# A change to a kernel

A Trainium2 kernel in raw Bass. Each change is traced through the code before it is run; then its result is given, and at the end why.

## The inputs

From the reference program:

~~~python
D_MODEL = 1024
BATCH = 1
SEQ = 2048
DEPTH = 1
N_MIXERS = 2
NORM_EPS = 1e-6
GLA_HEADS = 4
GLA_DK = D_MODEL // 2
GLA_DV = D_MODEL
GLA_DK_HEAD = GLA_DK // GLA_HEADS
GLA_DV_HEAD = GLA_DV // GLA_HEADS
GLA_RANK = 16
GLA_TAU = 16.0
GLA_CHUNK = 64
GLA_IN = 2 * GLA_DK + GLA_DV + GLA_RANK + GLA_DV
DSW_HEADS = 16
DSW_HEAD_DIM = D_MODEL // DSW_HEADS
DSW_WIDTH = DSW_HEADS * DSW_HEAD_DIM
DSW_GROUPS = ((128, 1), (512, 4), (2048, 16))
N_GROUPS = len(DSW_GROUPS)
DSW_IN = N_GROUPS * 3 * DSW_WIDTH + DSW_WIDTH
REL_BUCKETS = 32
REL_MAX_DIST = 2048
D_MIX = D_MODEL
M_HEADS = 4
M_DH = 96
M_W = M_HEADS * M_DH
M_CHUNK = 64
M_CONV = 4
A_HEADS = 6
A_KV = 2
A_DH = 64
A_W = A_HEADS * A_DH
A_KVW = A_KV * A_DH
WINDOW = 128
S_HEADS = 4
S_DH = 64
S_W = S_HEADS * S_DH
S_BLOCK = 128
EPS = 1e-6
SPLITS = (M_W, M_W, M_HEADS, M_HEADS, M_W,
          A_W, A_KVW, A_KVW, A_W,
          S_W, S_W, S_W, S_W)
N_IN = int(sum(SPLITS))
_drawn_inputs = setup_inputs
def setup_inputs(seed=0):
    out = dict(first_inputs(seed))
    for name, value in second_inputs(seed + 1).items():
        if name != "x":
            out[name + "_2"] = value
    return out
def setup_inputs(seed=0):
    import zlib
    import numpy as np
    out = dict(_drawn_inputs(seed))
    spreads = {}
    factors = {'g_post_2': 4.102,
     'm_conv_b_2': 6.072,
     'm_b_i_2': 64.0,
     'm_b_f_2': 24.224,
     'm_norm_g_2': 5.266,
     'm_skip_2': 8.0,
     'a_sinks_2': 25.303}
    for name, (base, spread) in spreads.items():
        noise = np.random.default_rng([zlib.crc32(name.encode()), seed]).standard_normal(out[name].shape)
        drawn = base * np.exp(spread * noise) if base else spread * noise
        out[name] = __import__('jax').numpy.asarray(drawn.astype(out[name].dtype))
    for name, factor in factors.items():
        out[name] = (out[name] * factor).astype(out[name].dtype)
    return out
~~~

## The kernel

This version passes the check below. Parts that the changes do not touch are left out, as marked.

~~~python
from contextlib import ExitStack
import concourse.bass as bass
from concourse import mybir
ALU = mybir.AluOpType
ACT = mybir.ActivationFunctionType
AX = mybir.AxisListType
F32 = mybir.dt.float32
BF16 = mybir.dt.bfloat16
U32 = mybir.dt.uint32
P = 128
S = 2048
D = 1024
T = 128
# ... lines 14 to 27 left out
class Link:
    def __init__(self, eng, sem, base):
        self.eng, self.sem, self.base, self.n = eng, sem, base, 0
    def done(self, ins):
        self.n += 1
        ins.then_inc(self.sem, 1)
        self.eng.wait_ge(self.sem, self.base + self.n)
# ... lines 35 to 44 left out
def gla_phase(nc, x, c, ada_w, ada_b, ada_b_cols, norm_g, w_in, w_alpha, b_alpha, norm_h, w_out, final_g, x1,
              w_all, h_hi, h_lo, mod, all_in, w_2, c_2_row, w_mod_t, b_mod_2, g_pre_2, w2_hi, w2_lo):
    with ExitStack() as ctx:
        def sb(name, shape, dt=F32):
            return ctx.enter_context(nc.sbuf_tensor("g_" + name, shape, dt))
# ... lines 50 to 60 left out
        def carve(n):
            at = used[0]
            used[0] += n
            assert used[0] <= NS * GIN
            return arena[:, at:at + n]
        def carve3(a, b):
            return carve(a * b).rearrange("p (a b) -> p a b", a=a)
# ... lines 68 to 81 left out
        ident = sb("ident", [P, P])
# ... lines 83 to 101 left out
        banks = [ctx.enter_context(nc.psum_tensor(f"g_bank{b}", [P, 512], F32)) for b in range(8)]
        G0, G1, TR, A, O0, O1, KV0, KV1 = banks
# ... lines 104 to 121 left out
        def slot(j):
# ... lines 123 to 132 left out
        def _(sp):
            def wait(name, v):
                if not (isinstance(v, int) and v <= 0):
                    sp.wait_ge(s[name], v)
# ... lines 137 to 141 left out
            for n in range(NW):
# ... lines 143 to 152 left out
                if n == KB:
                    sp.dma_start(xs[:, 0, :], x[0, 0:T, :]).then_inc(x_in[0], 16)
                    for dst, src in small:
                        sp.dma_start(dst, src).then_inc(s["consts_in"], 16)
            def load_piece(j):
                if j >= N_SIDE:
                    return
                if splits(j):
                    rows, cs = w2_piece(split_no(j))
                    sp.dma_start(slot(j), w_2[rows, cs]).then_inc(piece_in[j % 2], 16)
# ... lines 163 to 217 left out
        def _(pool):
            pool.memset(ones[:], 1.0).then_inc(s["pool_pre"], 1)
            pool.memset(ident[:], 0.0).then_inc(s["pool_pre"], 1)
            pool.memset(scan_keep[:], 1.0).then_inc(s["pool_pre"], 1)
            pool.memset(causal_f[:], 1.0).then_inc(s["pool_pre"], 1)
            pool.memset(eps_col, EPS).then_inc(s["pool_pre"], 1)
            pool.memset(one_col, 1.0).then_inc(s["pool_pre"], 1)
            pool.memset(floor_col, FLOOR).then_inc(s["pool_pre"], 1)
            pool.wait_ge(s["pool_pre"], 7)
            pool.affine_select(out=ident[:], in_=ident[:], compare_op=ALU.not_equal, fill=1.0, base=0,
                               pattern=[[-1, P]], channel_multiplier=1).then_inc(s["pool_pre"], 1)
            pool.memset(scan_keep[:].rearrange("p (c t) -> p c t", t=CH)[:, :, 0:1], 0.0).then_inc(s["pool_pre"], 1)
            pool.affine_select(out=causal_f[:], in_=causal_f[:], compare_op=ALU.is_ge, fill=0.0, base=0,
                               pattern=[[1, T]], channel_multiplier=-1).then_inc(s["pool_pre"], 1)
            pool.wait_ge(s["pool_pre"], 10)
            for h in range(GH):
                ins = pool.tensor_copy(causal[:, h * T:(h + 1) * T], causal_f[:])
            ins.then_inc(s["consts_ready"], 1)
# ... lines 236 to 251 left out
        def _(act):
            def wait(name, v):
                if not (isinstance(v, int) and v <= 0):
                    act.wait_ge(s[name], v)
            pre = Link(act, s["act_pre"], 0)
            act.preload_act_table_set("natural_log_exp_and_others")
            act.wait_ge(s["consts_ready"], 1)
            act.wait_ge(s["c_in"], 16)
            act.activation(c_t, c_col, ACT.Exp, scale=-1.0).then_inc(s["c_silu"], 1)
            def x_stats(i, par, half, link, squares=r_sb):
# ... lines 262 to 265 left out
                act.activation(rsx, lnx, ACT.Exp, scale=-0.5).then_inc(s["x_stat"], 1)
            def h_high(i):
                act.wait_ge(s["hf_done"], 2 * (i + 1))
                wait("r_done", 2 * i)
                act.activation(h_hi[:].rearrange("p k t -> p (k t)"), xn[:], ACT.Copy).then_inc(s["h_hi_done"], 1)
            def y_tail(i, link):
# ... lines 272 to 275 left out
                act.activation(rsy, lny, ACT.Exp, scale=-0.5).then_inc(s["y_stat"], 1)
            def og_high(i):
                for n, bank in enumerate((TR, G1)):
                    act.wait_ge(s["ogT_done"], 2 * i + n + 1)
                    wait("y_done", 2 * i)
                    act.activation(og_hi[:, n * 512:(n + 1) * 512], bank[:], ACT.Copy).then_inc(s["og_hi_done"], 1)
            ACT_LINKS = 9
            def piece_highs(jobs):
                for j in jobs:
                    if splits(j):
# ... lines 286 to 289 left out
                        act.activation(piece_hi[:, p % 2, :], slot(j), ACT.Copy).then_inc(s["piece_high"], 1)
            def c2_silu():
# ... lines 292 to 295 left out
                act.activation(e2, e2, ACT.Exp, scale=-1.0, bias=floor_col).then_inc(s["c2_link"], 1)
# ... lines 297 to 299 left out
                act.activation(e2, e2, ACT.Exp, scale=-1.0).then_inc(s["c2_link"], 1)
            def tile(i, par, half, first=False, last=False):
# ... lines 302 to 304 left out
                act.activation(glr[:], A[:, 0:T], ACT.Copy).then_inc(s["glr_copied"], 1)
                act.wait_ge(s["q_done"], i + 1)
                wait("scores_in", 4 * i)
                act.activation(qT, G0[:], ACT.Copy).then_inc(s["q_copied"], 1)
# ... lines 309 to 313 left out
                act.activation(kT, G0[:], ACT.Copy).then_inc(s["k_copied"], 1)
# ... lines 315 to 318 left out
                act.activation(e_q, tmp, ACT.Exp, scale=1.0 / TAU).then_inc(s["exp_q_done"], 1)
                act.activation(e_k, tmp, ACT.Exp, scale=-1.0 / TAU).then_inc(s["exp_k_done"], 1)
                act.activation(e_l, e_l, ACT.Exp, scale=1.0 / TAU).then_inc(s["exp_l_done"], 1)
                wait("o_done", i)
                act.activation(e_b, lg, ACT.Exp, scale=1.0 / TAU).then_inc(s["exp_b_done"], 1)
                for n, bank in enumerate((G0, G1)):
                    act.wait_ge(s["v_done"], 2 * i + n + 1)
                    act.activation(v_sb[:, n * 512:(n + 1) * 512], bank[:], ACT.Copy).then_inc(s["v_copied"], 1)
# ... lines 327 to 335 left out
                act.activation(klT, TR[:], ACT.Copy).then_inc(s["klT_copied"], 1)
# ... lines 337 to 354 left out
                act.activation(rso, lno, ACT.Exp, scale=-0.5).then_inc(s["o_stat"], 1)
                act.wait_ge(s["silu_arg"], i + 1)
                act.activation(sg, sg, ACT.Exp).then_inc(s["silu_exp"], 1)
            for kb in range(KB):
                act.wait_ge(slot_in[(KB + kb) % NS], 16 * ((KB + kb) // NS + 1))
                act.activation(wi_hi[:, kb, :], stage[:, (KB + kb) % NS, :], ACT.Copy).then_inc(s["w_hi"], 1)
# ... lines 361 to 375 left out
        def _(dve):
            def wait(name, v):
                if not (isinstance(v, int) and v <= 0):
                    dve.wait_ge(s[name], v)
            pre = Link(dve, s["dve_pre"], 0)
            dve.wait_ge(s["consts_ready"], 1)
# ... lines 382 to 408 left out
            def pieces(jobs):
                for j in jobs:
# ... lines 411 to 414 left out
                    else:
# ... lines 416 to 418 left out
                        at = slot(j)[:, 0:512]
# ... lines 420 to 432 left out
            def h_low(i):
                dve.wait_ge(s["h_hi_done"], i + 1)
                dve.wait_ge(s["hf_done"], 2 * (i + 1))
                dve.tensor_tensor(h_lo[:].rearrange("p k t -> p (k t)"), xn[:],
                                  h_hi[:].rearrange("p k t -> p (k t)"), ALU.subtract).then_inc(s["h_lo_done"], 1)
# ... lines 438 to 456 left out
            DVE_LINKS = 4
# ... lines 458 to 467 left out
            def tile(i, par, first=False, last=False):
# ... lines 469 to 528 left out
                dve.scalar_tensor_tensor(sg, r_sb, 0.0, sg, ALU.min, ALU.subtract).then_inc(s["silu_arg"], 1)
# ... lines 530 to 541 left out
            def low(kb):
                dve.wait_ge(s["w_hi"], kb + 1)
                dve.tensor_tensor(wi_lo[:, kb, :], stage[:, (KB + kb) % NS, :], wi_hi[:, kb, :],
                                  ALU.subtract).then_inc(s["w_lo"], 1)
            def modulation():
                dve.wait_ge(s["consts_in"], 16 * 7)
# ... lines 548 to 574 left out
        def _(pe):
            def wait(name, v):
                if not (isinstance(v, int) and v <= 0):
                    pe.wait_ge(s[name], v)
# ... lines 579 to 592 left out
            pe.wait_ge(s["consts_ready"], 1)
# ... lines 594 to 703 left out
MH, MD = 4, 96
# ... lines 705 to 708 left out
AH, AKV, AD = 6, 2, 64
AG = AH // AKV
AW = AH * AD
WINDOW = 128
SH, SD = 4, 64
SW = SH * SD
FROW = 32
# ... lines 716 to 729 left out
SLOPES = [2.0 ** (-8.0 * (h + 1) / AH) for h in range(AH)]
def mix_phase(nc, x1, w_all, h_hi, h_lo, mod, all_in, g_pre, conv_w, conv_b, wq, wk, b_i, b_f, norm_h, skip, sinks,
              ym_d, ya_d, sq_d, sk_d, sv_d, sz_d, gate_d):
    with ExitStack() as ctx:
        def sb(name, shape, dt=F32):
            return ctx.enter_context(nc.sbuf_tensor("m_" + name, shape, dt))
# ... lines 736 to 739 left out
        def carve(n, dt=F32):
            at = used[0]
            used[0] += n if dt == F32 else n // 2
            assert used[0] <= SIZE, used[0]
            v = arena[:, at:used[0]]
            return v if dt == F32 else v.bitcast(dt)
        def carve3(a, b, dt=F32):
            return carve(a * b, dt).rearrange("p (a b) -> p a b", a=a)
        pT_hl = carve(2 * AH * 2 * T, BF16).rearrange("p (v n t) -> p v n t", v=2, n=2 * AH)
        z_sb, e_sb = [carve(1024) for _ in range(2)], carve(1024)
        u_sb = carve3(MB, T + TAPS - 1)
        cv, ec, cu, skc = (carve3(MB, T) for _ in range(4))
        ct = ec
        va, vw = carve3(MH, MD + 1), carve3(MH, MD + 1)
        qT, kT, k_tok = carve3(MH, T), carve3(MH, T), carve3(MH, MD)
        dx = carve3(MH, T)
        C_st = [carve3(MH, MD + 1) for _ in range(NC)]
# ... lines 757 to 764 stand in the diff
        ya_hl = carve(2 * AG * T, BF16).rearrange("p (s n) -> p s n", s=2)
        sqk, sv = carve(2 * SW), carve(SW)
        sqk_hl = carve(4 * SW, BF16).rearrange("p (s n) -> p s n", s=2)
        rows = carve(10 * T)[0:MH, :].rearrange("p (n t) -> p n t", n=10)
        li, fr, ft, b_r, g_r, m_r, wi_r, ws_r, nm_r, nM_r = (rows[:, n, :] for n in range(10))
        xs = carve3(2, D)
        xn = carve(D)
        bias = carve3(AH, 2 * T)
# ... lines 773 to 782 stand in the diff
        def col(n):
            at[0] += n
            assert at[0] <= 176
            return cols[:, at[0] - n:at[0]]
        gp_col, h_scale = col(8), col(8)
        eps_col, one_col, floor_col, ssx, lnx, rsx = (col(1) for _ in range(6))
        cw_col, cb_col, hn_col, sk_col = col(TAPS * MB), col(MB), col(MB), col(MB)
        bi_col, bf_col, m_0, m_1 = col(1), col(1), col(1), col(1)
        g_col, x_col, carry = col(MH), col(3 * MH), col(MH)
        w_col, s_col, n_col = x_col[:, 0:MH], x_col[:, MH:2 * MH], x_col[:, 2 * MH:3 * MH]
        dn, rd, ssh, lnh, rsh = col(MH), col(MH), col(MH), col(MH), col(MH)
# ... lines 794 to 800 stand in the diff
                 "qk_scores dx_arg dx_exp dx_done kv_done state_done sz_done sz_read inter_done intra_done "
# ... lines 802 to 808 stand in the diff
        SMALL = 8 + 2 * len(PIECES)
        block = ctx.enter_context(nc.Block())
        def by_head(bank):
            return bank[0:MD, :].rearrange("p (h t) -> p h t", h=MH)
        def by_block(bank):
            return bank[:, 0:MB * T].rearrange("p (b t) -> p b t", b=MB)
        def waiter(eng):
            def wait(name, v):
                if not (isinstance(v, int) and v <= 0):
                    eng.wait_ge(s[name], v)
# ... lines 819 to 823 left out
        def _(sp):
# ... lines 825 to 827 left out
            for n, (h, b) in enumerate(PIECES):
                at, end = max(h * MD, b * P), min((h + 1) * MD, (b + 1) * P)
                for dst, src in ((wq_sb, wq), (wk_sb, wk)):
                    small.append((dst[at - b * P:end - b * P, n, :], src[h, at - h * MD:end - h * MD, :]))
            assert len(small) == SMALL
            sp.wait_ge(s["w_zeroed"], 2)
            for dst, src in small:
                sp.dma_start(dst, src).then_inc(s["consts_in"], 16)
# ... lines 836 to 842 left out
            def tile(i, par, half, first, last):
# ... lines 844 to 846 left out
                if first:
                    sp.dma_start(gate_d.rearrange("(b p) -> p b", p=P), mod[:, 16:24], allow_slow_non_contiguous=True)\
                      .then_inc(s["gate_out"], 16)
# ... lines 850 to 852 left out
                for g in range(2):
                    ps = slice(g * SD, (g + 1) * SD)
# ... lines 855 to 874 left out
            sp.wait_ge(s["gate_out"], 16)
        @block.gpsimd
        def _(pool):
            wait = waiter(pool)
            n_pre = [0]
            def pre(ins):
                n_pre[0] += 1
                ins.then_inc(s["pool_pre"], 1)
                pool.wait_ge(s["pool_pre"], n_pre[0])
            for w in (wq_sb, wk_sb):
                pool.memset(w[:], 0.0).then_inc(s["w_zeroed"], 1)
            pre(pool.memset(ones[:], 1.0))
            pre(pool.memset(eps_col, EPS))
            pre(pool.memset(one_col, 1.0))
            pre(pool.memset(floor_col, FLOOR))
            pre(pool.memset(ident[:], 0.0))
# ... lines 891 to 902 stand in the diff
            for v in (u_sb, C_st[0], m_0):
                pool.memset(v, 0.0)
            pool.memset(va[:, :, MD:MD + 1], 1.0).then_inc(s["consts_ready"], 1)
            pool.wait_ge(s["consts_ready"], 1)
            pre(pool.iota(bias[:, 0, :], pattern=[[-1, 2 * T]], base=WINDOW, channel_multiplier=1,
                          allow_small_or_imprecise_dtypes=True))
            for n in reversed(range(AH)):
                pre(pool.tensor_scalar(bias[:, n, :], bias[:, 0, :], -SLOPES[n], None, ALU.mult))
            pre(pool.affine_select(out=bias, in_=bias, compare_op=ALU.is_ge, fill=MASKED, base=WINDOW,
                                   pattern=[[0, AH], [-1, 2 * T]], channel_multiplier=1))
            pool.affine_select(out=bias, in_=bias, compare_op=ALU.is_ge, fill=MASKED, base=-1,
                               pattern=[[0, AH], [1, 2 * T]], channel_multiplier=-1).then_inc(s["bias_ready"], 1)
            pool.wait_ge(s["consts_in"], 16 * SMALL)
# ... lines 916 to 922 left out
            def split_ym(i):
# ... lines 924 to 927 left out
                pool.tensor_tensor(ym_hl[:, 1], ym, ym_hl[:, 0], ALU.subtract).then_inc(s["ym_split"], 1)
            def split_ya(i):
                pool.wait_ge(s["ya_done"], i + 1)
                wait("ya_out", 16 * i)
                pool.tensor_tensor(ya_hl[:, 0], ya, ones[:].broadcast_to([P, AG * T]), ALU.mult).then_inc(s["ya_split"], 1)
                pool.wait_ge(s["ya_split"], 2 * i + 1)
                pool.tensor_tensor(ya_hl[:, 1], ya, ya_hl[:, 0], ALU.subtract).then_inc(s["ya_split"], 1)
            def tile(i, par, half, first, last):
# ... lines 936 to 954 left out
                slot = i % 3
# ... lines 956 to 958 left out
                pool.tensor_tensor(av_hl[:, 1, slot, :], av, av_hl[:, 0, slot, :], ALU.subtract).then_inc(s["av_lo"], 1)
# ... lines 960 to 967 left out
                pool.tensor_tensor(sqk_hl[:, 1], sqk, sqk_hl[:, 0], ALU.subtract).then_inc(s["sqk_split"], 1)
# ... lines 969 to 974 left out
        def _(act):
            wait = waiter(act)
            act.preload_act_table_set("natural_log_exp_and_others")
            def x_stats(i, par, half, link):
# ... lines 979 to 983 left out
                act.activation(rsx, lnx, ACT.Exp, scale=-0.5).then_inc(s["x_stat"], 1)
            def h_high(i):
                act.wait_ge(s["hf_done"], 2 * i)
                wait("sv_done", i)
                act.activation(h_hi[:].rearrange("p k t -> p (k t)"), xn, ACT.Copy).then_inc(s["h_hi_done"], 1)
            def gate_out(name, bank, n, at, i, par):
                act.wait_ge(s[name + "_done"], i + 1)
                act.activation(z_sb[par][0:n, at[0]:at[1]], bank[0:n, 0:at[1] - at[0]], ACT.Copy)
                act.activation(e_sb[0:n, at[0]:at[1]], bank[0:n, 0:at[1] - at[0]], ACT.Relu, bias=floor_col)\
                   .then_inc(s[name + "_read"], 1)
            ACT_LINKS = 11
            def p_high(i):
                for n, bank in enumerate((B3, B4, B5)):
# ... lines 997 to 999 left out
                    act.activation(pT_hl[:, 0, 4 * n:4 * n + 4, :].rearrange("p (h k) t -> p h k t", k=2)[:, :, k0:2],
                                   bank[:].rearrange("p (h k t) -> p h k t", h=2, k=2)[:, :, k0:2], ACT.Copy)\
                       .then_inc(s["p_hi"], 1)
            def tile(i, par, half, first, last):
# ... lines 1004 to 1006 left out
                act.activation(u_sb[:, :, TAPS - 1:], by_block(G0), ACT.Copy).then_inc(s["u_copied"], 1)
                act.wait_ge(s["gates_read"], i + 1)
                link.done(act.activation(ft, fr, ACT.Abs))
                link.done(act.activation(ft, ft, ACT.Exp, scale=-1.0))
                act.activation(ft, ft, ACT.Ln, bias=one_col[0:MH]).then_inc(s["gate_abs"], 1)
                wait("silu_done", i)
                wait("sz_out", 16 * (i - 1) if not first else 0)
# ... lines 1014 to 1021 stand in the diff
                wait("cu_done", i)
                link.done(act.activation(ec, cv, ACT.Relu, bias=floor_col))
                link.done(act.activation(ec, ec, ACT.Exp, scale=-1.0, bias=floor_col))
                link.done(act.activation(ec, ec, ACT.Ln, bias=one_col))
                act.activation(ec, ec, ACT.Exp, scale=-1.0).then_inc(s["conv_exp"], 1)
                act.wait_ge(s["tv_done"], i + 1)
                wait("av_lo", i)
                act.activation(va[:, :, 0:MD], G1[:, 0:MW].rearrange("p (h e) -> p h e", h=MH), ACT.Copy)
                act.activation(av, G1[:, MW:MW + AKV * AD], ACT.Copy).then_inc(s["tv_copied"], 1)
# ... lines 1031 to 1034 left out
                act.activation(g_col, TR[:, 0:MH], ACT.Copy)
                act.activation(x_col, TR[:, MH:4 * MH], ACT.Exp)
                act.activation(carry[0:MD], TR[0:MD, 4 * MH:5 * MH], ACT.Exp).then_inc(s["cols_exp"], 1)
                act.wait_ge(s["dx_arg"], i + 1)
                act.activation(dx, dx, ACT.Exp).then_inc(s["dx_exp"], 1)
                gate_out("az", G0, P, (384, 768), i, par)
                act.wait_ge(s["qk_done"], i + 1)
                act.activation(qT[0:MD], by_head(B3), ACT.Copy, scale=MD ** -0.5)
                act.activation(kT[0:MD], by_head(B4), ACT.Copy).then_inc(s["qk_copied"], 1)
                act.wait_ge(s["sqk_done"], i + 1)
                wait("sqk_split", 2 * i)
                act.activation(sqk[:, 0:SW], G1[:, 0:SW], ACT.Copy, scale=SD ** -0.5).then_inc(s["sqk_copied"], 1)
                act.activation(sqk[:, SW:2 * SW], G1[:, SW:2 * SW], ACT.Copy).then_inc(s["sqk_copied"], 1)
                gate_out("sz", G0, P, (768, 1024), i, par)
                act.wait_ge(s["sz_read"], i + 1)
                link.done(act.activation(e_sb, e_sb, ACT.Exp, scale=-1.0, bias=floor_col))
                link.done(act.activation(e_sb, e_sb, ACT.Ln, bias=one_col))
                act.activation(e_sb, e_sb, ACT.Exp, scale=-1.0).then_inc(s["silu_rec"], 1)
                act.wait_ge(s["sv_done"], i + 1)
                wait("sv_out", 16 * i)
                act.activation(sv, G1[:, 0:SW], ACT.Copy).then_inc(s["sv_copied"], 1)
# ... lines 1056 to 1058 left out
                for h in range(MH):
                    ins = act.activation(dx[:, h, 0:MD], hh[:, h, :], ACT.Square, accum_out=ssh[:, h:h + 1])
                link.done(ins)
                link.done(act.activation(lnh, ssh, ACT.Ln, scale=1.0 / MD, bias=eps_col))
                act.activation(rsh, lnh, ACT.Exp, scale=-0.5).then_inc(s["h_done"], 1)
                act.wait_ge(s["max_done"], i + 1)
                act.activation(es, es, ACT.Exp)
                for n in range(AH):
                    at = sc[:, n, T if first else 0:2 * T]
                    ins = act.activation(at, at, ACT.Exp, bias=ngm[:, n:n + 1], accum_out=sm[:, n:n + 1])
                ins.then_inc(s["p_done"], 1)
            act.wait_ge(s["consts_ready"], 1)
# ... lines 1071 to 1073 left out
        def _(dve):
# ... lines 1075 to 1079 left out
            def h_make(i):
                for n, bank in enumerate((TR, B5)):
                    dve.wait_ge(s["xT_done"], 2 * (i - 1) + n + 1)
                    for m in range(4):
                        kb = 4 * n + m
                        ins = dve.tensor_scalar(xn[:, kb * T:(kb + 1) * T], bank[:, m * T:(m + 1) * T],
                                                h_scale[:, kb:kb + 1], h_shift[:, kb:kb + 1], ALU.mult, ALU.add)
                    ins.then_inc(s["hf_done"], 1)
            def h_low(i):
                dve.wait_ge(s["h_hi_done"], i)
# ... lines 1090 to 1096 stand in the diff
                wait("ym_split", 2 * i)
                for b in range(MB):
                    ins = dve.scalar_tensor_tensor(ym[:, b, :], B7[:, b * T:(b + 1) * T], hn_col[:, b:b + 1],
                                                   skc[:, b, :], ALU.mult, ALU.add)
                ins.then_inc(s["ym_mid"], 1)
                dve.wait_ge(s["ym_mid"], i + 1)
# ... lines 1103 to 1105 left out
            def p_scale(i):
# ... lines 1107 to 1112 left out
                dve.tensor_tensor(sc[:, :, k0:2 * T], sc[:, :, k0:2 * T], rs_a.unsqueeze(2).broadcast_to([P, AH, 2 * T - k0]),
                                  ALU.mult).then_inc(s["p_scaled"], 1)
            def p_low(i):
                for n, bank in enumerate((B3, B4, B5)):
# ... lines 1117 to 1119 left out
                    dve.tensor_tensor(lo, bank[:].rearrange("p (h k t) -> p h k t", h=2, k=2)[:, :, k0:2], hi, ALU.subtract)\
                       .then_inc(s["p_lo"], 1)
            def window_out(i, par):
                dve.wait_ge(s["av_done"], i + 1)
                wait("ya_split", 2 * i)
                dve.tensor_tensor(ya, B6[:, 0:AG * T], z_sb[par][:, 384:768], ALU.mult).then_inc(s["ya_done"], 1)
            def tile(i, par, half, first, last):
                link = Link(dve, s["dve_link"], DVE_LINKS * i)
                dve.wait_ge(s["gates_done"], i + 1)
                dve.tensor_scalar(li, TR[0:MH, 0:T], bi_col[0:MH], None, ALU.add)
                dve.tensor_scalar(fr, TR[FROW:FROW + MH, 0:T], bf_col[0:MH], None, ALU.add).then_inc(s["gates_read"], 1)
# ... lines 1131 to 1134 left out
                wait("neg_max_done", i)
                link.done(dve.scalar_tensor_tensor(fr, fr, 0.0, ft, ALU.min, ALU.subtract))
                link.done(dve.tensor_tensor_scan(b_r, keep[:], fr, 0.0, ALU.mult, ALU.add))
                link.done(dve.tensor_tensor(g_r, li, b_r, ALU.subtract))
                m_old, m_new = (m_0, m_1) if par == 0 else (m_1, m_0)
                link.done(dve.tensor_tensor_scan(m_r, g_r, g_r, m_old[0:MH], ALU.max, ALU.max))
# ... lines 1141 to 1152 stand in the diff
                dve.wait_ge(s["conv_exp"], i + 1)
                wait("skc_done", i)
                wait("qk_done", i)
                dve.tensor_tensor(cu, cv, ec, ALU.mult).then_inc(s["cu_done"], 1)
                dve.wait_ge(s["cols_exp"], i + 1)
                dve.wait_ge(s["neg_max_done"], i + 1)
                wait("h_done", i)
                for h in range(MH):
                    ins = dve.scalar_tensor_tensor(dx[:, h, :], B7[:, h * T:(h + 1) * T], g_col[:, h:h + 1],
# ... lines 1162 to 1167 left out
                dve.tensor_tensor(vw, va, s_col.unsqueeze(2).broadcast_to([P, MH, MD + 1]), ALU.mult)\
# ... lines 1169 to 1172 left out
                dve.tensor_copy(k_tok, B5[:, 0:MW].rearrange("p (h e) -> p h e", h=MH)).then_inc(s["ktok_copied"], 1)
                dve.wait_ge(s["dx_exp"], i + 1)
                dve.wait_ge(s["qk_scores"], i + 1)
                dve.tensor_tensor(dx, B6[:].rearrange("p (h t) -> p h t", h=MH), dx, ALU.mult)\
# ... lines 1177 to 1201 left out
                if first:
                    dve.wait_ge(s["bias_ready"], 1)
# ... lines 1204 to 1217 left out
            dve.wait_ge(s["consts_ready"], 1)
            dve.wait_ge(s["consts_in"], 16 * SMALL)
            dve.scalar_tensor_tensor(h_scale, mod[:, 8:16], 1.0, gp_col, ALU.add, ALU.mult).then_inc(s["scale_ready"], 1)
            dve.wait_ge(s["scale_ready"], 1)
# ... lines 1222 to 1227 left out
        def _(pe):
# ... lines 1229 to 1247 left out
            pe.wait_ge(s["consts_ready"], 1)
# ... lines 1249 to 1260 left out
            def turn_p(i, first):
                pe.wait_ge(s["p_scaled"], i + 1)
                for n, bank in enumerate((B3, B4, B5)):
                    for k in range(4):
                        head, half = 2 * n + k // 2, k % 2
# ... lines 1266 to 1269 left out
            def p_times_v(i, first):
# ... lines 1271 to 1274 left out
                for n, (half, v, p) in enumerate(terms):
                    slot = (i if half else i - 1) % 3
# ... lines 1277 to 1282 left out
            def turn_h(i):
                pe.wait_ge(s["hh_done"], i + 1)
                flat = hh.rearrange("p h e -> p (h e)")
                for b in range(MB):
                    ins = pe.transpose(B7[:, b * T:(b + 1) * T], flat[:, b * P:(b + 1) * P], ident[:])
                ins.then_inc(s["hT_done"], 1)
            def tile(i, par, half, first, last):
# ... lines 1290 to 1292 left out
                cs = slice(C0["i"], C0["i"] + FROW + MH)
                mm3(TR[0:FROW + MH, 0:T], [(w_hi[:, kb, cs], w_lo[:, kb, cs], h_hi[:, kb, :], h_lo[:, kb, :])
                                           for kb in range(KB)], "gates_done")
                wait("hf_done", 2 * i)
                by_feature(G0, [(C0["u"] + b * P, P) for b in range(MB)], "u_done")
# ... lines 1298 to 1304 left out
                by_feature(G0, [(C0["aq"] + n * P, P) for n in range(AG + 1)], "aqk_done")
                if not first:
                    turn_p(i - 1, i == 1)
                    turn_h(i - 1)
                pe.wait_ge(s["mz_read"], i + 1)
                if first:
# ... lines 1311 to 1329 stand in the diff
                if first:
                    pe.wait_ge(s["consts_in"], 16 * SMALL)
                for n, (h, b) in enumerate(PIECES):
                    hs = slice(h * T, (h + 1) * T)
                    first_b, last_b = (h, b - 1) not in PIECES, (h, b + 1) not in PIECES
                    pe.matmul(B3[0:MD, hs], wq_sb[:, n, :], cu[:, b, :], start=first_b, stop=last_b)
                    ins = pe.matmul(B4[0:MD, hs], wk_sb[:, n, :], cu[:, b, :], start=first_b, stop=last_b)
# ... lines 1337 to 1342 left out
                for h in range(MH):
                    ins = pe.transpose(B5[:, h * MD:(h + 1) * MD], kT[0:MD, h, :], ident[0:MD, 0:MD])
                ins.then_inc(s["ktok_turned"], 1)
                wait("ya_done", i)
                for h in range(MH):
                    ins = pe.matmul(B6[:, h * T:(h + 1) * T], kT[0:MD, h, :], qT[0:MD, h, :], start=True, stop=True)
# ... lines 1349 to 1353 left out
                for h in range(MH):
                    ins = pe.matmul(B3[0:MD, h * (MD + 1):(h + 1) * (MD + 1)], k_tok[:, h, :], vw[:, h, :],
# ... lines 1356 to 1362 left out
                by_feature(G0, [(C0["sz"] + n * P, P) for n in range(2)], "sz_done")
                wait("state_done", i)
                for h in range(MH):
                    ins = pe.matmul(B4[:, h * (MD + 1):(h + 1) * (MD + 1)], qT[0:MD, h, :], C_st[par][0:MD, h, :],
# ... lines 1367 to 1369 left out
                by_token(G1, C0["sv"], SW, "sv_done")
                pe.wait_ge(s["dx_done"], i + 1)
                for h in range(MH):
                    ins = pe.matmul(B7[:, h * (MD + 1):(h + 1) * (MD + 1)], dx[:, h, :], va[:, h, :],
                                    start=True, stop=True)
                ins.then_inc(s["intra_done"], 1)
# ... lines 1376 to 1393 stand in the diff
            turn_h(NT - 1)
            p_times_v(NT - 1, False)
NY = (MW + AW + SW) // P
T2 = 2 * T
NP2 = S // T2
UNITS = 4
def stick_phase(nc, x1, g_post, w2_hi, w2_lo, gate_d, ym_d, ya_d, sq_d, sk_d, sv_d, sz_d, out):
    with ExitStack() as ctx:
        def sb(name, shape, dt=F32):
            return ctx.enter_context(nc.sbuf_tensor("s_" + name, shape, dt))
# ... lines 1404 to 1420 left out
        zero, nothing = sb("zero", [P, P], BF16), sb("nothing", [P, 512], BF16)
# ... lines 1422 to 1424 left out
        keep = sb("keep", [P, 2, T2])
# ... lines 1426 to 1429 left out
        banks = [ctx.enter_context(nc.psum_tensor(f"s_bank{b}", [P, 512], F32)) for b in range(8)]
# ... lines 1431 to 1441 left out
            def wait(name, v):
                if v > 0:
                    eng.wait_ge(s[name], v)
# ... lines 1445 to 1463 left out
        def _(sp):
# ... lines 1465 to 1468 left out
            def weights():
# ... lines 1470 to 1473 left out
                for dst, src in ((g_row[:], gate_d), (gp_row[:], g_post[0])):
                    sp.dma_start(dst, src.partition_broadcast(P)).then_inc(s["consts_in"], 16)
# ... lines 1476 to 1521 left out
        def _(pool):
            wait = waiter(pool)
            n_pre = [0]
            def pre(ins):
                n_pre[0] += 1
                ins.then_inc(s["pool_pre"], 1)
                pool.wait_ge(s["pool_pre"], n_pre[0])
# ... lines 1529 to 1538 left out
            for n in range(2):
                pre(pool.memset(keep[:, n], 1.0))
                pre(pool.affine_select(out=keep[:, n], in_=keep[:, n], compare_op=ALU.is_gt, fill=0.0,
                                       base=-T * (1 - n), pattern=[[1, T2]], channel_multiplier=-1))
                pre(pool.tensor_scalar(cap[:, n], keep[:, n], 0.5, -2.0 * MASKED, ALU.subtract, ALU.mult))
            pool.memset(cols[:, 42:43], 0.0).then_inc(s["consts_ready"], 1)
# ... lines 1545 to 1550 left out
        def _(act):
            wait = waiter(act)
            act.preload_act_table_set("natural_log_exp_and_others")
            act.wait_ge(s["consts_ready"], 1)
# ... lines 1555 to 1558 left out
            def exp_ln(g, k, diagonal, pair):
                act.wait_ge(s["abs_done"], g + 1)
                act.activation(ab[k], ab[k], ACT.Exp, scale=-1.0).then_inc(s["act_link"], 1)
# ... lines 1562 to 1566 left out
            def ys_high(n):
                act.wait_ge(s["ys_done"], n + 1)
                act.activation(ys_hi[:].rearrange("p b t -> p (b t)"), ys, ACT.Copy).then_inc(s["ys_hi_done"], 1)
            def y_out(n, k):
                act.wait_ge(s["y_done"], 4 * n + k + 1)
                wait("y_used", 4 * (n - 1) + k + 1)
                act.activation(y_sb[:, k, :], M[:], ACT.Copy).then_inc(s["y_read"], 1)
# ... lines 1574 to 1580 left out
                else:
# ... lines 1582 to 1585 left out
                    act.activation(rsy[:, tt:tt + 1], lny[:, tt:tt + 1], ACT.Exp, scale=-0.5).then_inc(s["y_stat"], 1)
# ... lines 1587 to 1601 left out
        def _(dve):
            wait = waiter(dve)
            dve.wait_ge(s["consts_ready"], 1)
            def rows():
                dve.wait_ge(s["consts_in"], 32)
# ... lines 1607 to 1630 left out
            def low(g, k, diagonal, pair):
                dve.wait_ge(s["hi_done"], g + 1)
                dve.tensor_tensor(lo[k][:], sp_[k], hi[k][:], ALU.subtract).then_inc(s["lo_done"], 1)
            def exponent(g, k, diagonal, pair):
                dve.wait_ge(s["cs_done"], g + 1)
                wait("av_done", g - 3)
                dve.tensor_tensor(ar[k][:], zs[k][:], C[k % 2][:], ALU.subtract).then_inc(s["arg_done"], 1)
            def gate(n):
# ... lines 1639 to 1646 left out
                dve.tensor_tensor(ys_lo[:].rearrange("p b t -> p (b t)"), ys, ys_hi[:].rearrange("p b t -> p (b t)"),
                                  ALU.subtract).then_inc(s["ys_lo_done"], 1)
# ... lines 1649 to 1678 left out
        def _(pe):
            wait = waiter(pe)
            pe.wait_ge(s["consts_ready"], 1)
# ... lines 1682 to 1786 left out
def _w_in_2_columns():
# ... lines 1788 to 1790 left out
    at, lies = 0, {}
# ... lines 1792 to 1827 left out
~~~

## The check

Each version is built for the chip and then run in the instruction-level simulator with its race detector on. The run must end, and the outputs must be finite and agree with the reference within bounds. A version can fail by a data race, a semaphore race, a deadlock, NaN or inf, wrong values, a read of memory that it has not written, or a refusal by the build. The simulator fills memory that was never written with NaN and refuses most reads of bytes that still belong to an earlier tile.

## Change 1, to the kernel above

~~~diff
--- before.py
+++ after.py
@@ -757,8 +757,10 @@
         nb, hh = carve3(MH, MD + 1), carve3(MH, MD)
         ym = carve3(MB, T)
         ym_hl = carve(2 * MB * T, BF16).rearrange("p (s b t) -> p s b t", s=2, b=MB)
-        aq = carve3(AG, T)
-        ak, av = carve3(2, T), carve(AKV * AD)
+        q_st = carve(AKV * AG * T, BF16).rearrange("p (g n) -> p g n", g=AKV)
+        k_st = carve(2 * AKV * T, BF16).rearrange("p (s g t) -> p s g t", s=2, g=AKV)
+        k_lo = carve(2 * T, BF16).rearrange("p (s t) -> p s t", s=2)
+        av = carve(AKV * AD)
         av_hl = carve(2 * 3 * AKV * AD, BF16).rearrange("p (v s n) -> p v s n", v=2, s=3)
         sc = carve3(AH, 2 * T)
         ya = carve(AG * T)
@@ -773,10 +775,7 @@
         maskneg = sb("maskneg", [P, T])
         ident, ones = sb("ident", [P, P]), sb("ones", [P, 1])
         keep = sb("keep", [MH, T])
-        sel = sb("sel", [3 * FROW, MH, P], BF16)
-        sel_f = sb("sel_f", [FROW, MH, P])
-        nm3 = sb("nm3", [3 * FROW, T], BF16)
-        diag = sb("diag", [MH, MH])
+        sel = sb("sel", [MH, MH, P])
         wq_sb, wk_sb = sb("wq", [P, len(PIECES), MD]), sb("wk", [P, len(PIECES), MD])
         cols = sb("cols", [P, 176])
         at = [0]
@@ -794,7 +793,7 @@
         snk, mx, ngm, es, sm, rs_a = (col(AH) for _ in range(6))
         banks = [ctx.enter_context(nc.psum_tensor(f"m_bank{b}", [P, 512], F32)) for b in range(8)]
         G0, G1, TR, B3, B4, B5, B6, B7 = banks
-        names = ("w_zeroed max_rows_done consts_in pool_pre consts_ready bias_ready scale_ready gate_out "
+        names = ("w_zeroed aqk_high consts_in pool_pre consts_ready bias_ready scale_ready gate_out "
                  "x_stat xn_done xT_done hf_done h_hi_done h_lo_done "
                  "gates_done gates_read gate_abs u_done u_copied mz_done mz_read aqk_done aqk_copied tv_done tv_copied "
                  "cols_done neg_max_done cols_exp az_done az_read qk_done qk_copied ktok_turned ktok_copied sqk_done sqk_copied "
@@ -802,7 +801,7 @@
                  "sv_done sv_copied conv_done conv_link conv_exp cu_done skc_done vw_done num_done h_sq h_done hT_done ym_mid ym_done ym_split "
                  "scores_done hh_done max_done p_done p_scaled pT_done p_hi p_lo av_hi av_lo av_done ya_done ya_split "
                  "rows_done silu_rec silu_done p_link sqk_split ym_out ya_out sq_out sk_out sv_out sz_out dve_pre act_pre dve_link act_link "
-                 "head_2_scored").split()
+                 ).split()
         sem = phase_semaphores(nc, ctx, "m_")
         s = {n: sem(n) for n in names}
         x_in = [sem(f"x_in{n}") for n in range(2)]
@@ -891,12 +890,9 @@
             pre(pool.affine_select(out=ident[:], in_=ident[:], compare_op=ALU.not_equal, fill=1.0, base=0,
                                    pattern=[[-1, P]], channel_multiplier=1))
             pre(pool.memset(keep[:], 1.0))
-            pool.memset(nm3[:], 0.0)
-            pre(pool.memset(sel_f[:], 0.0))
-            pre(pool.affine_select(out=sel_f[:], in_=sel_f[:], compare_op=ALU.not_equal, fill=1.0, base=0,
+            pre(pool.memset(sel[:], 0.0))
+            pre(pool.affine_select(out=sel[:], in_=sel[:], compare_op=ALU.not_equal, fill=1.0, base=0,
                                    pattern=[[-1, MH], [0, P]], channel_multiplier=1))
-            for n in range(3):
-                pre(pool.tensor_copy(sel[n * FROW:(n + 1) * FROW], sel_f[:]))
             pre(pool.memset(maskneg[:], 0.0))
             pre(pool.affine_select(out=maskneg[:], in_=maskneg[:], compare_op=ALU.is_ge, fill=MASKED, base=0,
                                    pattern=[[1, T]], channel_multiplier=-1))
@@ -1014,8 +1010,12 @@
                 gate_out("mz", G1, P, (0, 384), i, par)
                 act.wait_ge(s["aqk_done"], i + 1)
                 wait("scores_done", i)
-                act.activation(aq.rearrange("p j t -> p (j t)"), G0[:, 0:AG * T], ACT.Copy, scale=AD ** -0.5)
-                act.activation(ak[:, par, :], G0[:, AG * T:AG * T + T], ACT.Copy).then_inc(s["aqk_copied"], 1)
+                for g in range(AKV):
+                    ps = slice(g * AD, (g + 1) * AD)
+                    act.activation(q_st[ps, g, :], G0[ps, 0:AG * T], ACT.Copy, scale=AD ** -0.5)
+                    for to in range(AKV):
+                        ins = act.activation(k_st[to * AD:(to + 1) * AD, par, g, :], G0[ps, AG * T:AG * T + T], ACT.Copy)
+                ins.then_inc(s["aqk_high"], 1)
                 if not first:
                     p_high(i - 1)
                 act.wait_ge(s["conv_done"], i + 1)
@@ -1090,7 +1090,7 @@
                 dve.wait_ge(s["hf_done"], 2 * i)
                 dve.tensor_tensor(h_lo[:].rearrange("p k t -> p (k t)"), xn, h_hi[:].rearrange("p k t -> p (k t)"),
                                   ALU.subtract).then_inc(s["h_lo_done"], 1)
-            DVE_LINKS = 19
+            DVE_LINKS = 16
             def heads_out(i, par):
                 dve.wait_ge(s["hT_done"], i + 1)
                 dve.wait_ge(s["skc_done"], i + 1)
@@ -1141,12 +1141,14 @@
                 link.done(dve.tensor_scalar(wi_r, m_r, -1.0, m_old[0:MH], ALU.mult, ALU.add))
                 link.done(dve.tensor_scalar(ws_r, g_r, m_r[:, T - 1:T], None, ALU.subtract))
                 link.done(dve.tensor_tensor(m_new[0:MH], b_r[:, T - 1:T], m_r[:, T - 1:T], ALU.add))
-                link.done(dve.tensor_scalar(diag[:], ident[0:MH, 0:MH], wi_r[:, T - 1:T], None, ALU.mult))
-                dve.scalar_tensor_tensor(nm_r, b_r, -1.0, m_r, ALU.mult, ALU.subtract).then_inc(s["rows_done"], 1)
-                link.done(dve.tensor_scalar(nm3[0:MH], m_r, -1.0, None, ALU.mult))
-                link.done(dve.scalar_tensor_tensor(nM_r, m_r, -1.0, nm3[0:MH], ALU.mult, ALU.subtract))
-                link.done(dve.tensor_copy(nm3[FROW:FROW + MH], nM_r))
-                dve.tensor_tensor(nm3[2 * FROW:2 * FROW + MH], nM_r, nm3[FROW:FROW + MH], ALU.subtract).then_inc(s["max_rows_done"], 1)
+                link.done(dve.scalar_tensor_tensor(nm_r, b_r, -1.0, m_r, ALU.mult, ALU.subtract))
+                dve.tensor_scalar(nM_r, m_r, -1.0, None, ALU.mult).then_inc(s["rows_done"], 1)
+                dve.wait_ge(s["aqk_high"], i + 1)
+                for g in range(AKV):
+                    ps, other = slice(g * AD, (g + 1) * AD), slice((1 - g) * AD, (2 - g) * AD)
+                    dve.scalar_tensor_tensor(q_st[other, g, :], G0[ps, 0:AG * T], AD ** -0.5, q_st[ps, g, :], ALU.mult, ALU.subtract)
+                    ins = dve.tensor_tensor(k_lo[ps, par, :], G0[ps, AG * T:AG * T + T], k_st[ps, par, g, :], ALU.subtract)
+                ins.then_inc(s["aqk_copied"], 1)
                 if not first:
                     heads_out(i - 1, 1 - par)
                     p_low(i - 1)
@@ -1311,19 +1313,20 @@
                     arrived(3)
                 by_token(G1, C0["mv"], MW + AKV * AD, "tv_done")
                 pe.wait_ge(s["rows_done"], i + 1)
-                pe.matmul(TR[0:MD, 4 * MH:5 * MH], keep[:, 0:MD], diag[:], start=True, stop=True)
+                for h in range(MH):
+                    pe.matmul(TR[0:MD, 4 * MH + h:4 * MH + h + 1], sel[:, h, 0:MD], wi_r[:, T - 1:T],
+                              start=True, stop=True)
                 for n, row in enumerate((g_r, wi_r, ws_r, nm_r)):
                     ins = pe.transpose(TR[:, n * MH:(n + 1) * MH], row, ident[0:MH, 0:MH])
                 ins.then_inc(s["cols_done"], 1)
+                wait("ym_mid", i)
+                for h in range(MH):
+                    ins = pe.matmul(B7[:, h * T:(h + 1) * T], sel[:, h, :], nM_r, start=True, stop=True)
+                ins.then_inc(s["neg_max_done"], 1)
                 pe.wait_ge(s["aqk_copied"], i + 1)
                 if first:
                     arrived(4)
                 by_feature(G0, [(C0["az"] + n * P, P) for n in range(AG)], "az_done")
-                wait("ym_mid", i)
-                pe.wait_ge(s["max_rows_done"], i + 1)
-                for h in range(MH):
-                    ins = pe.matmul(B7[:, h * T:(h + 1) * T], sel[:, h, :], nm3[:], start=True, stop=True)
-                ins.then_inc(s["neg_max_done"], 1)
                 if not first:
                     p_times_v(i - 1, i == 1)
                 pe.wait_ge(s["cu_done"], i + 1)
@@ -1376,18 +1379,15 @@
                 pe.wait_ge(s["state_done"], i + 1)
                 if not last:
                     pe.wait_ge(s["hf_done"], 2 * (i + 1))
-                for head in (0, 1, 2, 4, 5, 3):
-                    if head == 3:
-                        pe.wait_ge(s["head_2_scored"], i + 1)
+                for head in range(AH):
+                    g, j = head // AG, head % AG
+                    ps, js = slice(g * AD, (g + 1) * AD), slice(j * T, (j + 1) * T)
                     for half in range(1 if first else 0, 2):
                         slot = par if half else 1 - par
-                        g, j = head // AG, head % AG
-                        ps = slice(g * AD, (g + 1) * AD)
                         at = (head % 2) * 2 * T + half * T
-                        ins = pe.matmul((B3, B5, B6)[head // 2][:, at:at + T], aq[ps, j, :], ak[ps, slot, :],
-                                        start=True, stop=True)
-                    if head == 2:
-                        ins.then_inc(s["head_2_scored"], 1)
+                        bank = (B3, B5, B6)[head // 2][:, at:at + T]
+                        pe.matmul(bank, q_st[:, g, js], k_st[:, slot, g, :], start=True, stop=False)
+                        ins = pe.matmul(bank, q_st[ps, g, js], k_lo[ps, slot, :], start=False, stop=True)
                 ins.then_inc(s["scores_done"], 1)
             all_tiles(tile)
             turn_p(NT - 1, False)
~~~

### Trace

1. The hunks, in order.
- 757: fp32 `aq`, `ak` become bf16 `q_st` [128,2,384], `k_st` [128,2,2,128], `k_lo` [128,2,128] in the arena.
- 773: `sel` becomes fp32 [4,4,128]; `sel_f`, `nm3`, `diag` go.
- 794, 802: `aqk_high` is added; `max_rows_done`, `head_2_scored` go.
- 891: Pool builds `sel` directly; the `nm3` memset goes.
- 1014: ACT copies G0 into `q_st[ps, g]` and both halves of `k_st`, increments `aqk_high`.
- 1090: `DVE_LINKS` 19 to 16.
- 1141: DVE writes `nM_r`; waits `aqk_high`; reads G0, writes low parts, increments `aqk_copied`.
- 1311: four one-column matmuls into TR columns 16 to 19; the B7 matmuls move up and read `nM_r`.
- 1376: scores become two bf16 matmuls per region in B3, B5, B6, heads in order 0 to 5, without `head_2_scored`.

2. Space. Before: `aq` 384 + `ak` 256 = 640 words. After: 384 + 256 + 128 = 768 words, 512 bytes more. `SIZE` is left out, so the `carve` assert cannot be summed. `sel` grows from 1 KiB to 2 KiB per partition and `sel_f` (2 KiB) goes.

3. Link count. The old hunk has seven `link.done` calls: `wi_r`, `ws_r`, `m_new`, `diag`, `nm3[0:MH]`, `nM_r`, the copy. The new one has four: `wi_r`, `ws_r`, `m_new`, `nm_r`. 19 − 3 = 16, which matches.

4. `sel`. The select fills 1.0 where p − h = 0, so `sel[p,h,:]` is 1 for p = h. `sel[:, h, 0:MD]` is [4,96], the moving operand is [4,1], and the output on 96 partitions is `wi_r[h, 127]`, the value that `keep`·`diag` gave. Each matmul is a single start/stop group, and a start clears bits, not data, so columns 16 to 19 keep their values. `rows_done` now sits on the `nM_r` instruction; `wi_r`, `ws_r`, `nm_r` have each completed by a link before it.

5. B7 moved up. PE waits `rows_done >= i+1` and `ym_mid >= i` first. Can `ym_mid` deadlock? It comes from `heads_out(i-1)` on DVE, which now stands after `wait aqk_high >= i+1`. ACT raises `aqk_high` after `aqk_done >= i+1` and `scores_done >= i`, both raised by PE earlier. `heads_out` needs `hT_done`, from `turn_h(i-1)`, also earlier on PE. `skc_done` for tile i−1 depends on the previous tile. No cycle shows. For the rewrite of `nM_r` in tile i+1, `wait("neg_max_done", i)` at the head of the gate chain closes the hazard.

6. ACT copies. Counts: `aqk_high` and `aqk_copied` each rise by one per tile; tile 0 waits for 1, tile 7 for 8, tile 15 for 16. The overwrite of `k_st[:, par]` and `q_st` follows `scores_done >= i`, and DVE's writes follow that through `aqk_high`. The increment is on the last of six activations; the Trainium skill (PSUM) states the ScalarE queue is strict FIFO. G0: DVE reads after ACT has finished, PE rewrites it after `aqk_copied`. ACT's next G0 read waits for `az_done`. For g = 0, to = 1, the input starts at PSUM partition 0 and the output at SBUF partition 64; both starts are quadrant boundaries, and whether ScalarE may shift so the Trainium skill does not say.

7. DVE low parts. g = 0: `q_st[64:128, 0] = G0[0:64]·0.125 − q_st[0:64, 0]`. g = 1: `q_st[0:64, 1] = G0[64:128]·0.125 − q_st[64:128, 1]`. Each has one PSUM input and one SBUF input, both starting on the same partition, so the two-SBUF-input hang condition is not met. Read and written bytes are disjoint. Every half of `q_st`, `k_st[.., par]` and `k_lo[.., par]` is written before its first read; tile 0 uses only half = 1, slot 0.

8. Values. The first matmul contracts 128 rows: q_hi·k_hi + q_lo·k_hi, since `k_st[:, slot, g]` holds k_hi twice. The second, over `ps`, adds q_hi·k_lo. Only q_lo·k_lo is dropped, about 2^-16 relative. Each group is start, then accumulate, with no other start between them, so the written-bits are right.

9. The removed wait. Old order: heads 0, 1 (g = 0, B3), 2 (g = 0, B5), 4, 5 (g = 1, B6), then 3 (g = 1, B5) after `head_2_scored`. Operands on partitions 0:64 and 64:128 are different row tiles, and B5 was the one bank written from both. The Trainium skill (PSUM) states that different row tiles must not access one bank at the same time, that software must synchronise them, and that the measured collision was between row tiles of one tiling mode. Does the new order bring two such writes together?

10. B5 in a middle tile, in issue order:
- head 2, half 0, columns 0:128: full 128 rows, start; then rows 0:64, accumulate.
- head 2, half 1, columns 128:256: full; rows 0:64.
- head 3, half 0, columns 256:384: full; rows 64:128.
- head 3, half 1, columns 384:512: full; rows 64:128.
In tile 0 only the half-1 entries run. Tile 15 equals the middle tile. All outputs cover the four quadrants.

11. So B5 still receives a write from row tile 0:64 (head 2) and one from row tile 64:128 (head 3), and no semaphore lies between them. What lies between is one full-array matmul, `q_st[:, 1, js]`, into the same bank. The Trainium skill (TensorE) states that matmuls start and end in program order and that overlap arises between distinct row groups. The full matmul uses the rows of both neighbours, so it shares rows with the 0:64 matmul before it and with the 64:128 matmul after it. On that statement the 64:128 write cannot start before the full matmul has streamed, and that one cannot stream before the 0:64 matmul has. The two half-tile writes are never adjacent in the queue. Program order alone is not a completion signal, so the separation rests on the shared rows and not on a wait. B3 sees only rows 0:64 and full; B6 only rows 64:128 and full.

12. Neighbouring phases. The waits `state_done >= i+1` and `hf_done >= 2(i+1)` before the scores are unchanged, so B3 and B5 are free as before. The reader of the scores is left out; `scores_done` still sits on the last matmul.

13. Weighing. Counts, coverage and values close. No fault is certain. The possible faults, by which is met first: the arena assert with an unseen `SIZE`, a refusal of the partition-shifted ACT and DVE writes, then a bank conflict in B5. The riskiest new access is `pe.matmul(bank, q_st[ps, g, js], k_lo[ps, slot, :], ...)` for head 3 into B5 without `head_2_scored`; the line that closes it is the full-array `pe.matmul(bank, q_st[:, g, js], k_st[:, slot, g, :], start=True, stop=False)` issued ahead of it. The forecast is a pass, with a B5 bank conflict as the main alternative.

Verdict before the run: it passes the check (chance of passing: 57 in 100).

### Result

The version failed with a data race.

~~~text
PsumBankConflict: PSUM bank conflict (core 0): PE WRITE(m_bank5) and the earlier PE WRITE(m_bank5) both use PSUM bank 5, partitions 0-31, and nothing orders them: the earlier instruction is PE instruction #7072 and engine PE is only synchronized with PE instructions through #6986. PSUM collision: two Tensor Engine matmuls from different row tiles (stationary operands at SBUF partitions 0 and 64, tiling mode 64x128) write the same PSUM bank quadrant (partitions 0-127 and 0-127) without ordering. The PE array runs different row tiles of one tiling mode concurrently; on trn2 this is NRT error 1004 (PSUM_COLLISION) at 4 or more fp32 columns per matmul and silently wrong sums at 1-2 columns.
Prior Instruction I-15815 :  PE Matmult out=[dt.float32@m_bank5_set+128:[[512, 128], [1, 128]]] in=[dt.bfloat16@m_arena_set+24378:[[47600, 64], [1, 128]], dt.bfloat16@m_arena_set+23354:[[47600, 64], [1, 128]]] start_tensor_calc=False stop_tensor_calc=True tile_size=(64, 128) tile_position=(0, 0) 
Current Instruction I-15817 :  PE Matmult out=[dt.float32@m_bank5_set+384:[[512, 128], [1, 128]]] in=[dt.bfloat16@m_arena_set+3070778:[[47600, 64], [1, 128]], dt.bfloat16@m_arena_set+3069882:[[47600, 64], [1, 128]]] start_tensor_calc=False stop_tensor_calc=True tile_size=(64, 128) tile_position=(64, 0) 
~~~

## Trying a fix

The message pairs PE #7072 (I-15815), which writes m_bank5 from column 128, with I-15817, which writes from column 384. In tile 0 these are head 2 and head 3, half 1: the `k_lo` matmuls with `q_st[ps, g, js]` on partitions 0:64 and 64:128. They are different row tiles in mode 64x128. Only head 3's full-array matmul lies between them, and PE is synchronized only through #6986. Step 11 named this pair but took shared rows for an order. The change set it off by dropping `head_2_scored` while keeping half-array matmuls. PE has to see head 2's last write complete before head 3. A semaphore supplies that; placing head 3 last keeps the wait off heads 4 and 5. B3 takes only row tile 0 here and B6 only row tile 64, so neither needs a wait.

~~~diff
--- before.py
+++ after.py
@@ -794,5 +794,5 @@
         banks = [ctx.enter_context(nc.psum_tensor(f"m_bank{b}", [P, 512], F32)) for b in range(8)]
         G0, G1, TR, B3, B4, B5, B6, B7 = banks
-        names = ("w_zeroed aqk_high consts_in pool_pre consts_ready bias_ready scale_ready gate_out "
+        names = ("w_zeroed aqk_high head_2_scored consts_in pool_pre consts_ready bias_ready scale_ready gate_out "
                  "x_stat xn_done xT_done hf_done h_hi_done h_lo_done "
                  "gates_done gates_read gate_abs u_done u_copied mz_done mz_read aqk_done aqk_copied tv_done tv_copied "
@@ -1380,5 +1380,7 @@
                 if not last:
                     pe.wait_ge(s["hf_done"], 2 * (i + 1))
-                for head in range(AH):
+                for head in (0, 1, 2, 4, 5, 3):
+                    if head == 3:
+                        pe.wait_ge(s["head_2_scored"], i + 1)
                     g, j = head // AG, head % AG
                     ps, js = slice(g * AD, (g + 1) * AD), slice(j * T, (j + 1) * T)
@@ -1389,4 +1391,6 @@
                         pe.matmul(bank, q_st[:, g, js], k_st[:, slot, g, :], start=True, stop=False)
                         ins = pe.matmul(bank, q_st[ps, g, js], k_lo[ps, slot, :], start=False, stop=True)
+                    if head == 2:
+                        ins.then_inc(s["head_2_scored"], 1)
                 ins.then_inc(s["scores_done"], 1)
             all_tiles(tile)
~~~

Head 2's last matmul raises `head_2_scored` once per tile, and PE waits for i + 1 before head 3, so both B5 row tiles are ordered. The increment precedes its wait, so it cannot deadlock. Two names went and `aqk_high` came, so restoring one leaves the semaphore count as before the change. Tile 0 failed at its scores; a later reader or tile could still reveal a hidden fault, but counts and accumulation groups close, so a pass is likely. Chance of passing: 88 in 100.

The patched version passed the check.

The pass confirms that a completion wait between heads 2 and 3 is enough for the race detector; the patched version was not run on a chip. It cures the fault and gives up the change's plain head order and its removal of the wait. "B6 only row tile 64" holds for the half-array matmuls alone: B6 also takes 128-row matmuls, as B3 does. The printed loop shows no other bank to mend.

## Why change 1 failed

The rule that decides the case is in the message and in the Trainium skill (PSUM): two matmuls from different row tiles of one tiling mode may not write the same quadrant of one bank unordered, and software has to synchronise them. Before the change, `pe.wait_ge(s["head_2_scored"], i + 1)` ahead of head 3 did so.

On a chip such a collision gives error 1004. Whether the 128-row matmul between the two prevents the overlap there was not run.

The trace in hindsight. Steps 9 and 10 found the right place: the removed wait, bank B5, heads 2 and 3, and the rule. Step 11 went wrong. It noted "no semaphore lies between them", then concluded "the 64:128 write cannot start before the full matmul has streamed".

That was an inference from program order and shared rows, and the check does not accept it as an order between the two writes. The rule quoted in step 9 asks for software synchronisation, and step 11 itself admitted that the separation rested "not on a wait".

The printed code gave a hint, though not a proof, since its B6 matmuls used rows 64:128 only: the old loop moved head 3 to the end, with four B6 matmuls in between in a middle tile, and still waited on `head_2_scored`. Step 13 named a matmul, not a wait, as the closing line. Its other suspicions, arena space and partition-shifted writes, did not stop the build, and the patched version passes with both unchanged.

To carry over. When a change removes a TensorE self-wait or reshapes matmul operands, list for each PSUM bank the operands' start partition and row count, and the output partitions, of every matmul that writes it. Two matmuls from different row tiles of one tiling mode whose outputs share a quadrant of one bank need between them a semaphore wait that shows the earlier one complete, or an explicit drain; another matmul issued in between does not count as one.
